# A change to a kernel

A Trainium2 kernel in raw Bass. Each change is traced through the code before it is run; then its result is given, and at the end why.

## The inputs

From the reference program:

~~~python
D_MODEL = 1024
BATCH = 1
SEQ = 1024
DEPTH = 1
DEC_BATCH = 1
DEC_SEQ = 32
PAST_LEN = 256
CHUNK = 64
A_HEADS = 8
A_DK = 128
A_DV = 128
A_WIDTH = A_HEADS * A_DK
POOL_WINDOWS = (2, 4, 8, 16)
POOL_GROUPS = 4
POOL_GDIM = 128
B_WIDTH = POOL_GROUPS * POOL_GDIM
POOL_BUF = max(POOL_WINDOWS) - 1
D_FF = 2816
PLE_DIM = 256
IN_WIDTH = 4 * A_WIDTH + B_WIDTH + 2 * D_MODEL
IN_SPLITS = (A_WIDTH, 2 * A_WIDTH, 3 * A_WIDTH, 4 * A_WIDTH,
             4 * A_WIDTH + B_WIDTH, 4 * A_WIDTH + B_WIDTH + D_MODEL)
N_NORMS = 8
EPS = 1e-6
kernel_name = 'hgrn2_pool_macaron_streaming_step'
_drawn_inputs = setup_inputs
def setup_inputs(seed: int = 0) -> dict:
    key = jax.random.key(seed)
    ks = jax.random.split(key, 24)
    def nrm(k, shape, scale):
        return jax.random.normal(k, shape, jnp.float32) * scale
    return {
        'x_prompt': nrm(ks[0], (BATCH, SEQ, D_MODEL), 1.0),
        'x_sample': nrm(ks[1], (DEC_BATCH, DEC_SEQ, D_MODEL), 1.0),
        'p_prompt': nrm(ks[2], (DEPTH, BATCH, SEQ, PLE_DIM), 1.0),
        'p_sample': nrm(ks[3], (DEPTH, DEC_BATCH, DEC_SEQ, PLE_DIM), 1.0),
        'state_hgrn': nrm(ks[4], (DEPTH, DEC_BATCH, A_HEADS, A_DK, A_DV), 0.5),
        'state_pool': nrm(ks[5], (DEPTH, DEC_BATCH, POOL_BUF, B_WIDTH), 1.0),
        'norm_gains': 1.0 + nrm(ks[6], (DEPTH, N_NORMS, D_MODEL), 0.02),
        'lb_logits': nrm(ks[7], (DEPTH + 1, A_WIDTH), 0.1),
        'w_ffn1_gu': nrm(ks[8], (DEPTH, D_MODEL, 2 * D_FF), D_MODEL ** -0.5),
        'w_ffn1_down': nrm(ks[9], (DEPTH, D_FF, D_MODEL), D_FF ** -0.5),
        'w_in': nrm(ks[10], (DEPTH, D_MODEL, IN_WIDTH), D_MODEL ** -0.5),
        'a_gnorm': 1.0 + nrm(ks[11], (DEPTH, A_DV), 0.02),
        'w_a_up': nrm(ks[12], (DEPTH, A_WIDTH, D_MODEL), A_WIDTH ** -0.5),
        'w_pool': nrm(ks[13], (DEPTH, POOL_GROUPS, POOL_GDIM, POOL_GDIM), POOL_GDIM ** -0.5),
        'pool_scale': 1.0 + nrm(ks[14], (DEPTH, B_WIDTH), 0.1),
        'w_b_up': nrm(ks[15], (DEPTH, B_WIDTH, D_MODEL), B_WIDTH ** -0.5),
        'w_out': nrm(ks[16], (DEPTH, D_MODEL, D_MODEL), D_MODEL ** -0.5),
        'w_ffn2_gu': nrm(ks[17], (DEPTH, D_MODEL, 2 * D_FF), D_MODEL ** -0.5),
        'w_ffn2_down': nrm(ks[18], (DEPTH, D_FF, D_MODEL), D_FF ** -0.5),
        'w_ple_proj': nrm(ks[19], (DEPTH, PLE_DIM, D_MODEL), PLE_DIM ** -0.5),
        'w_ple_gate': nrm(ks[20], (DEPTH, D_MODEL, D_MODEL), D_MODEL ** -0.5),
    }
def setup_inputs(seed=0):
    import zlib
    import numpy as np
    out = dict(_drawn_inputs(seed))
    spreads = {}
    factors = {}
    for name, (base, spread) in spreads.items():
        noise = np.random.default_rng([zlib.crc32(name.encode()), seed]).standard_normal(out[name].shape)
        drawn = base * np.exp(spread * noise) if base else spread * noise
        out[name] = __import__('jax').numpy.asarray(drawn.astype(out[name].dtype))
    for name, factor in factors.items():
        out[name] = (out[name] * factor).astype(out[name].dtype)
    return out
~~~

## The kernel

This version passes the check below. Parts that the changes do not touch are left out, as marked.

~~~python
from contextlib import ExitStack
import concourse.bass as bass
from concourse import mybir
ALU = mybir.AluOpType
ACT = mybir.ActivationFunctionType
F32 = mybir.dt.float32
F16 = mybir.dt.float16
BF16 = mybir.dt.bfloat16
U8 = mybir.dt.uint8
AX_X = mybir.AxisListType.X
P = 128
D_MODEL, SEQ, DEC_SEQ, D_FF = 1024, 1024, 32, 2816
HEADS, DK = 8, 128
POOL_WINDOWS, POOL_BUF = (2, 4, 8, 16), 15
# ... lines 15 to 21 left out
N = T // G
# ... lines 23 to 126 left out
GATE_BUFS = 4
# ... lines 128 to 130 left out
def y_adds(q, m, g):
    tiles = [(m2, g2) for _, _, _, m2, g2 in y_tiles(q)]
    before = tiles[:tiles.index((m, g)) + 1]
    return q * (KD - 1) * G + sum(m2 > 0 for m2, _ in before)
# ... lines 135 to 139 left out
class Plan:
    def __init__(self):
        uses = [0] * 8
        unit, ready, sums, his, plain, used, first = 0, 0, 0, 0, 0, 0, 0
# ... lines 144 to 148 left out
        for name in ORDER:
# ... lines 150 to 153 left out
            for n in group:
                s, turns = STAGES[n], turns_of(n)
                self.base[n] = list(uses)
                self.unit0[n], self.ready0[n], self.load0[n] = unit, ready, list(loads)
# ... lines 158 to 161 left out
                ready += prepared_of(n)
# ... lines 163 to 182 left out
            ready += ready_step * (turns - 1)
# ... lines 184 to 218 left out
    def product(self, name, p, k, e):
        banks = pair_banks(name)
        b = banks[k][e]
        order = [n for n in range(PRODUCTS) if b in banks[n]]
        return b, p * len(order) + (self.base[name][b] + order.index(k))
# ... lines 224 to 241 left out
        b, uses = self.job(name, i, jobs_of(name, kind).index((t, G - 1)))
        return b, uses + 1
    def raw_freed(self, name, p, u):
# ... lines 245 to 248 left out
        return "ready", p * self.ready_step[name] + (self.ready0[name] + (4 if u == 2 else 7))
    def slots_freed(self, name):
# ... lines 251 to 257 left out
        freed[self.slot(name, F_SLOT)] = "ready", p * self.ready_step[name] + (self.ready0[name] + 6)
        for k in range(PRODUCTS):
            b, uses = self.product(name, p, k, 1)
# ... lines 261 to 288 left out
def build(nc, xT, pT, weights, cols, lbT, consts, masks, inv_count, state_in, pool_in,
          out_x, out_states, out_pools):
    plan = Plan()
    with ExitStack() as ctx:
# ... lines 293 to 301 left out
        u1 = sb("u1", [P, TP], F32)
        cst = sb("cst", [P, 2 * P], F32)
# ... lines 304 to 311 left out
        bank = [ctx.enter_context(nc.psum_tensor(f"bank{b}", [P, 512], F32)) for b in range(8)]
        ident, ones = cst[:, 0:P], cst[:, P:2 * P]
# ... lines 314 to 417 left out
        def ssq(g):
            return u1[:, g * N:(g + 1) * N]
# ... lines 420 to 474 left out
        x_loaded = [[sem(f"x_loaded{g}_{n}") for n in range(SQUARE_PARTS)] for g in range(G)]
# ... lines 476 to 552 left out
        def freed_sem(b):
            return {None: unit_used, "sums": wsum_ready, "ready": unit_ready, "scaled": scaled}[b] if b not in range(8) else bank_full[b]
        @block.sync
        def _(sp):
# ... lines 557 to 593 left out
            def load_folds(name, f, j, k):
                b, uses = plan.product(name, DOWN_PAIRS * j - 1, k, 1) if j else plan.product(
# ... lines 596 to 601 left out
            for name in ORDER:
# ... lines 603 to 669 left out
                for q in (0, 2):
                    if name == Y_STAGES[q][1]:
                        pairs = Y_STAGES[q][0]
                        for k in (2, 3, 4):
                            b, uses = plan.product(pairs, STAGES[pairs]["pairs"] - 1, k, 1)
# ... lines 675 to 686 left out
        def _(pool):
# ... lines 688 to 691 left out
            def pair(name, p):
                kh = kh_of(name, p) if isinstance(p, int) else KH
                a, b, c, d = (raw(plan.slot(name, u), kh) for u in range(RAWS))
                f = raw(plan.slot(name, F_SLOT), kh)
                tmp = wtmp[:, 0, 0:kh * P]
                sums, his = plan.sum0[name], plan.hi0[name]
                def whi(k):
                    pool.wait_ge(whi_ready, p * PRODUCTS + (his + k + 1))
                def lo(k):
                    whi(k)
                    slot = plan.slot(name, OP_SLOT + k)
                    nc.gpsimd.tensor_tensor(low(slot, kh), weight_source(name, k, kh), high(slot, kh), ALU.subtract)\
                        .then_inc(unit_ready, 1)
                def summed(out, in0, in1, op):
                    nc.gpsimd.tensor_tensor(out, in0, in1, op).then_inc(wsum_ready, 1)
                pool.wait_ge(scaled, p * RAWS + (sums + 4))
                if isinstance(p, int) and p == 0:
                    if plan.ready0[name]:
                        pool.wait_ge(unit_ready, plan.ready0[name])
                    freed = plan.slots_before(name).get(plan.slot(name, F_SLOT))
                    if freed is not None:
                        pool.wait_ge(freed_sem(freed[0]), freed[1])
                else:
                    pool.wait_ge(whi_ready, p * PRODUCTS + (his - PRODUCTS + 6))
                    pool.wait_ge(unit_ready, p * plan.ready_step[name] + plan.ready0[name])
                summed(tmp, c, d, ALU.add)
                pool.wait_ge(wsum_ready, p * RAWS + (sums + 1))
                summed(f, tmp, a, ALU.subtract)
                lo(0)
                lo(1)
                pool.wait_ge(wsum_ready, p * RAWS + (sums + 2))
                lo(2)
                summed(c, a, c, ALU.subtract)
                pool.wait_ge(wsum_ready, p * RAWS + (sums + 3))
                lo(3)
                lo(4)
                pool.wait_ge(unit_ready, p * plan.ready_step[name] + (plan.ready0[name] + 3))
                summed(f, b, f, ALU.subtract)
                pool.wait_ge(wsum_ready, p * RAWS + (sums + 4))
                lo(5)
                lo(6)
            def pads():
                last = "ffn1_last"
                b, uses = plan.job(last, 0, G * len(STAGES[last]["ks"]) - 1)
                pool.wait_ge(bank_full[b], uses + 1)
                pool.wait_ge(norm_full, CALLS.index(("pre", 1, 2)) + 1)
                for a in (V[:, T:TP], Q[:, T:TP], K_[:, T:TP], att):
                    nc.gpsimd.memset(a, 0.0).then_inc(pads_set, 1)
                nc.gpsimd.memset(smask, 1.0).then_inc(pads_set, 1)
                pool.wait_ge(pads_set, 5)
                nc.gpsimd.memset(smask.rearrange("p (c t) -> p c t", t=C)[:, :, 0], 0.0).then_inc(pads_set, 1)
            for name in ORDER:
                s = STAGES[name]
                if name in BESIDE:
                    continue
                if "pairs" in s:
                    beside = [n for n in ORDER if BESIDE.get(n) == name]
                    if "passes" in s:
                        for p in range(s["pairs"]):
                            pair(name, p)
                        continue
                    if name == "heads":
                        pads()
                    pair(name, 0)
                    for n in beside:
                        for u in range(units_of(n)):
                            split(n, 0, u)
                    with pool.Fori(1, s["pairs"]) as p:
                        pair(name, p)
                        for n in beside:
                            for u in range(units_of(n)):
                                split(n, p, u)
                    continue
                if s["turns"] >= 3:
                    with pool.Fori(0, s["turns"]) as i:
                        for u in range(s["units"]):
                            split(name, i, u)
                else:
                    for i in range(s["turns"]):
                        for u in range(s["units"]):
                            split(name, i, u)
        @block.tensor
        def _(pe):
            def take(b, uses):
                if not (isinstance(uses, int) and uses == 0):
                    pe.wait_ge(bank_read[b], uses)
            def turn(name, i, kind, rhs, ready=None, hooks=None, order=None, ts=None):
                s = STAGES[name]
                starts = [sum(s["ks"][:t]) for t in range(len(s["ks"]))]
                seen = set()
                for pos, (t, g) in enumerate(jobs_of(name, kind)):
                    if ts and t not in ts:
                        continue
                    b, uses = plan.job(name, i, pos)
                    take(b, uses)
                    for k in range(s["ks"][t]):
                        if ready:
                            ready(i, t, g, pos, k)
                        u, q = divmod(starts[order[t] if order else t] + k, UT)
                        if u not in seen:
                            seen.add(u)
                            pe.wait_ge(unit_ready, i * plan.ready_step[name] + (plan.ready0[name] + u + 1))
                        slot = plan.slot(name, u)
                        whi = ring[:, slot, q * P:(q + 1) * P]
                        wlo = ring[:, slot, (UT + q) * P:(UT + q + 1) * P]
                        out = bank[b][:, 0:N]
                        end = k == s["ks"][t] - 1
                        nc.tensor.matmul(out, whi, rhs(t, k, g, 0), start=(k == 0), stop=False)
                        nc.tensor.matmul(out, whi, rhs(t, k, g, 1), start=False, stop=False)
                        mm = nc.tensor.matmul(out, wlo, rhs(t, k, g, 0), start=False, stop=end)
                        if end:
                            mm.then_inc(bank_full[b], 1)
                        elif g == G - 1 and q == UT - 1:
                            mm.then_inc(unit_used, 1)
                        if not end and hooks and (pos, k) in hooks:
                            for f in hooks[(pos, k)]:
                                f()
# ... lines 809 to 821 stand in the diff
                        if e == 0:
                            pe.wait_ge(unit_ready, p * plan.ready_step[name] + (plan.ready0[name] + k + 1))
                        out = bank[b][:, 0:N]
                        for kk in range(kh):
                            whi = ring[:, slot, kk * P:(kk + 1) * P]
                            wlo = ring[:, slot, (UT + kk) * P:(UT + kk + 1) * P]
                            xhi, xlo = (rhs(k, e, kk, w) for w in range(2))
                            end = kk == kh - 1
                            nc.tensor.matmul(out, whi, xhi, start=(kk == 0 and fresh(name, k)), stop=False,
                                             skip_group_check=True)
                            nc.tensor.matmul(out, whi, xlo, start=False, stop=False, skip_group_check=True)
                            mm = nc.tensor.matmul(out, wlo, xhi, start=False, stop=end, skip_group_check=True)
                        mm.then_inc(bank_full[b], 1)
                        for f in (hooks or {}).get((k, e), []):
                            f()
            def norm(c):
                what, n, g = CALLS[c]
                if c >= 2:
                    what2, n2, g2 = CALLS[c - 2]
                    if what2 == "pre":
                        pe.wait_ge(hfull_ready, PARTS * (G * n2 + g2 + 1))
                    else:
                        pe.wait_ge(x_updated, count_before(UPDATE_PARTS, n2, g2) + UPDATE_PARTS[n2])
                if c < 2:
                    for k in range(KD):
                        if k % (KD // SQUARE_PARTS) == 0:
                            pe.wait_ge(own_squares, SQUARE_PARTS * g + k // (KD // SQUARE_PARTS) + 1)
                        mm = nc.tensor.matmul(rinv(c), ones, hq(0, g)[:, k, :], start=(k == 0), stop=(k == KD - 1))
                    mm.then_inc(norm_full, 1)
                    return
                if what == "pre":
                    pe.wait_ge(sums_ready, G * n + g - 1)
                else:
                    pe.wait_ge(ysq_added, y_adds(n, KD - 1, g))
                nc.tensor.matmul(rinv(c), ones, ssq(g), start=True, stop=True).then_inc(norm_full, 1)
            def hid_rhs(base):
                return lambda t, k, g, w: hid[:, base + k, g, w * N:(w + 1) * N]
            def h_wait(p):
                def ready(i, t, g, pos, k):
                    if isinstance(i, int) and i == 0 and t == 0 and k % PART == 0:
                        pe.wait_ge(h_ready, PARTS * (G * p + g) + k // PART + 1)
                return ready
            def t_wait(p):
                def ready(k, e):
                    if k in (2, 3, 4, 6):
                        n = {2: 2, 3: 3, 4: 1, 6: 4}[k]
                        pe.wait_ge(t_ready, 8 * p + T_ORDER[p].index(n) * 2 + e + 1)
                return ready
            def up(f, hooks):
# ... lines 871 to 877 stand in the diff
                name, last = f"ffn{f + 1}_down", f"ffn{f + 1}_last"
                for p in range(STAGES[name]["pairs"]):
                    j, mp = divmod(p, DOWN_PAIRS)
                    def ready(k, e, j=j, mp=mp):
                        if mp + k + e == 0:
                            pe.wait_ge(hidden_ready, 48 * f + 4 + 2 * min(2 * KH * (j + 1), KF))
                        if mp + e == 0 and k in t_loaded:
                            pe.wait_ge(t_loaded[k], 16 * (PASSES * f + j + 1))
                    def rhs(k, e, kk, w, j=j):
                        if k in t_loaded:
                            return ops[:, e, k, kk, w * N:(w + 1) * N]
                        return hid[:, 2 * KH * j + 2 * kk + (k > 0), 2 * e + (k == 5), w * N:(w + 1) * N]
                    pair(name, p, ready, rhs=rhs)
                turn(last, 0, "G", hid_rhs(0), None, hooks)
            def calls(*cs):
                return [lambda c=c: norm(c) for c in cs]
            def piece(head, kind, r, fill):
                b, uses = plan.piece(head, kind, r)
                take(b, uses)
                fill(b).then_inc(bank_full[b], 1)
            def head_transposes(head, kind, src):
                for r, (j0, j1) in enumerate(TOK_TILES):
                    def fill(b, j0=j0, j1=j1):
                        for j in range(j0, j1):
                            w = min(P, TP - j * P)
                            last = nc.tensor.transpose(bank[b][0:w, (j - j0) * P:(j - j0 + 1) * P],
                                                       src[:, j * P:j * P + w], ident)
                        return last
                    piece(head, kind, r, fill)
            def score_part(kind, kk, qq, c):
                keys, queries = kk[:, c * C:(c + 1) * C], qq[:, c * C:(c + 1) * C]
                if kind == "L32":
                    return keys[:, 0:32], queries[:, 32:C]
                if kind == "L16":
                    return keys, queries.rearrange("p (b t) -> p b t", b=2)[:, :, 16:32]
                return keys, queries
            def head_scores(head, kind, kk, qq):
                wide = C if kind == "D16" else 32
                for r, (c0, c1) in enumerate([(0, PT), (PT, NC)]):
                    def fill(b, c0=c0, c1=c1):
                        for c in range(c0, c1):
                            h0, at = C * (c % 2), (c - c0) // 2 * wide
                            keys, queries = score_part(kind, kk, qq, c)
                            out = bank[b][h0:h0 + keys.shape[1], at:at + wide]
                            if kind == "L16":
                                out = out.rearrange("p (b t) -> p b t", b=2)
                            last = nc.tensor.matmul(out, keys, queries, start=True, stop=True)
                        return last
                    piece(head, kind, r, fill)
            def head_updates(head, rs):
                banks = [plan.piece(head, "P", r) for r in rs]
                for b, uses in banks:
                    take(b, uses)
                for n in range(len(P_CHUNKS[rs[0]])):
                    for r, (b, _) in zip(rs, banks):
                        c = P_CHUNKS[r][n]
                        h0, j = C * (c % 2), c // 2
                        mm = nc.tensor.matmul(bank[b][:, n * P:(n + 1) * P],
                                              ktok[h0:h0 + C, j * P:(j + 1) * P],
                                              vtok[h0:h0 + C, j * P:(j + 1) * P], start=True, stop=True)
                        if n == len(P_CHUNKS[r]) - 1:
                            mm.then_inc(bank_full[b], 1)
            def head_outputs(head):
                pe.wait_ge(chain_ready, head + 1)
                for r, (j0, j1) in enumerate(O_PAIRS):
                    def fill(b, j0=j0, j1=j1):
                        for j in range(j0, j1):
                            w = min(P, TP - j * P)
                            nc.tensor.matmul(bank[b][0:w, (j - j0) * P:(j - j0 + 1) * P], att[0:w, j * P:j * P + w],
                                             vtok[0:w, j * P:(j + 1) * P],
                                             start=(j == j0), stop=True, skip_group_check=True)
                        for c in range(max(2 * j0, 1), min(2 * j1, NC)):
                            h0, n = C * (c % 2), c // 2 - j0
                            last = nc.tensor.matmul(bank[b][h0:h0 + C, n * P:(n + 1) * P],
                                                    W[5][:, c * C:(c + 1) * C], Sn(c - 1 if c < PT else S_IN),
                                                    start=False, stop=True, skip_group_check=True)
                        return last
                    piece(head, "O", r, fill)
            def output_transposes(turn_head, head):
                for r in range(len(O_PAIRS)):
# ... lines 958 to 969 left out
            def values(h):
# ... lines 971 to 974 left out
                for k in (3, 6):
                    for e in range(2):
                        b, uses = plan.product("heads", h * 2 - 3, k, e)
# ... lines 978 to 1004 left out
            def head_pairs(h, ready=None):
                for a in range(2):
                    pair("heads", h * 2 + (a - 2), None if a else ready, head_hooks(h)[a])
            head_pairs(1, t_wait(1))
# ... lines 1009 to 1023 left out
            pair("gates", 0, None, {(1, 1): [lambda: output_transposes(HEADS, HEADS - 1)]})
# ... lines 1025 to 1027 left out
            with pe.Fori(1, KD) as i:
                pair("gates", i)
# ... lines 1030 to 1048 left out
        def _(act):
# ... lines 1050 to 1053 left out
            act.dma_start(cst[:], consts).then_inc(ones_loaded, 16)
# ... lines 1055 to 1096 left out
            def silus(f, ns):
                pairs = [pos for pos, (t, _) in enumerate(jobs_of(UPS[f][0], "G")) if t % 2 == 0]
# ... lines 1099 to 1129 left out
            def silu_pair(f, p, e):
                name = UPS[f][1]
                for k in (1, 5):
                    b, uses = plan.product(name, p, k, e)
# ... lines 1134 to 1140 left out
            def product_before(name, i):
                def freed(k):
                    b, uses = plan.product(name, i, k, 1)
# ... lines 1144 to 1233 left out
            def odd_high_half(f, kk, m, tiles):
# ... lines 1235 to 1238 left out
                if isinstance(kk, int) and kk == FOLDS - 1:
                    b, uses = plan.product(UPS[f][1], KF - 3, 1, 1)
# ... lines 1241 to 1265 left out
            def square_y(q, m, g, src, scale=1.0):
                if m == 0:
                    return nc.scalar.activation(ssq(g), src, ACT.Square, scale=scale)
# ... lines 1269 to 1428 left out
            def chained(name, p, k, e):
                b, uses = plan.product(name, p, k, e)
# ... lines 1431 to 1437 left out
            def sums_read(name, p, *ks):
                for k in ks:
                    for e in range(2):
                        b, uses = plan.product(name, p, k, e)
# ... lines 1442 to 1449 left out
            def orows(head):
                for r, (j0, j1) in enumerate(O_PAIRS):
                    b, _ = plan.piece(head, "O", r)
# ... lines 1453 to 1494 left out
            def by_tokens(head, kind, dst):
                for r, (j0, j1) in enumerate(TOK_TILES):
                    wait_piece(head, kind, r)
                    b, _ = plan.piece(head, kind, r)
# ... lines 1499 to 1504 left out
            def osquares(head):
                for r, (j0, j1) in enumerate(O_PAIRS):
                    wait_piece(head, "O", r)
                    b, _ = plan.piece(head, "O", r)
# ... lines 1509 to 1631 left out
            def u_copy(j, p, e):
# ... lines 1633 to 1640 left out
                act.wait_ge(bank_read[b], plan.product("heads", p, 5, e)[1] + 1)
# ... lines 1642 to 1709 left out
            def y_gain(n):
                _, _, _, m, g = y_tiles(3)[n]
                y = hidv[:, Y0 + m, g, :]
                nc.scalar.activation(y, y, ACT.Copy, scale=gain(7, m))
            def gate_sigmoids(ns):
                for n in ns:
                    name, i, pos, m, g = y_tiles(3)[n]
                    ba, uses_a = plan.job(name, i, pos - 1)
                    if n >= GATE_BUFS:
                        _, _, _, m2, g2 = y_tiles(3)[n - GATE_BUFS]
# ... lines 1720 to 1812 left out
        def _(dve):
# ... lines 1814 to 1827 left out
            def square_sum(p, g):
# ... lines 1829 to 1832 left out
                V_.tensor_tensor(ssq(g), sq[:, 0, :], sq[:, 1, :], ALU.add).then_inc(sums_ready, 1)
# ... lines 1834 to 1860 left out
            def add_square(q, m, g):
                if m:
# ... lines 1863 to 1866 left out
                    V_.tensor_tensor(ssq(g), ssq(g), square_buf(q, n), ALU.add).then_inc(ysq_added, 1)
# ... lines 1868 to 1885 left out
            def down(q):
                before, last = seam_tiles(q)
                def add(ts):
                    for *_, m, g in ts:
# ... lines 1890 to 1980 left out
            def pair(f, p, odd, between={}):
                name = UPS[f][1]
                def tile(k, e, partial=None):
                    if partial is not None:
                        b, uses = plan.product(name, p, partial, e)
                        dve.wait_ge(bank_read[b], uses + 1)
                    b, uses = plan.product(name, p, k, e)
# ... lines 1988 to 2022 left out
                for e in range(2):
                    dve.wait_ge(silu_ready, p * 2 + (2 * STAGES[name]["pairs"] * f + e + 1))
                    b, uses = plan.product(name, p, 6, e)
# ... lines 2026 to 2042 left out
            def up(f, between=None):
                p = 2 * f
                if f == 0:
# ... lines 2046 to 2051 left out
                    pair(f, 0, False, {2: lambda: t_block(p, (4,)), 4: lambda: t_lows(p, 4)})
                else:
# ... lines 2054 to 2062 left out
                    pair(f, 0, False, {0: lambda: t_lows(p, 3), 1: lambda: t_lows(p, 1), 2: lambda: t_block(p, (4,)),
# ... lines 2064 to 2074 left out
                pair(f, 1, True, run(even(1, 1)))
                pair(f, 2, False, run(odd(2, 1)))
                pair(f, 3, True, run(even(3, 2)))
                pair(f, 4, False, run(odd(4, 2) + [(0, even_sum, 0, first_fold), (5, even_low_half, 0, first_fold)]))
                pair(f, 5, True, run(even(5, 3) + [(2, odd_sum, 0, 3, first_fold), (2, odd_sum, 0, 2, first_fold),
                                                   (4, odd_sum, 0, 4, first_fold), (5, odd_low_half, 0, 1, first_fold),
                                                   (5, odd_low_half, 0, 2, first_fold)]))
                pair(f, 6, False, run(odd(6, 3)))
                with dve.Fori(4, KF // 2 - 2) as j:
                    pair(f, j * 2 - 1, True, run(even(j * 2 - 1, j)))
                    pair(f, j * 2, False, run(odd(j * 2, j)))
                pair(f, KF - 5, True, run(even(KF - 5, FOLDS - 2)))
                pair(f, KF - 4, False, run(odd(KF - 4, FOLDS - 2)))
                pair(f, KF - 3, True, run(even(KF - 3, FOLDS - 1, 1)))
# ... lines 2089 to 2115 left out
            def down_pairs(q):
# ... lines 2117 to 2119 left out
                for p in range(pairs):
                    j, mp = divmod(p, DOWN_PAIRS)
                    def tile(k, e, partial=None):
                        if partial is not None:
                            b, uses = plan.product(name, p, partial, e)
                            dve.wait_ge(bank_read[b], uses + 1)
                        b, uses = plan.product(name, p, k, e)
# ... lines 2127 to 2135 left out
                    for e in range(2):
                        if p:
                            b, uses = plan.product(name, p - 1, 5, e)
# ... lines 2139 to 2175 left out
                    if j:
                        for n, ks in enumerate(((1, 5), (4, 6))):
                            for k in ks:
                                for e in range(2):
                                    b, uses = plan.product(name, p, k, e)
# ... lines 2181 to 2189 left out
            def silu(t, dst, g, n):
                b, _ = plan.head0_job(t, g)
# ... lines 2192 to 2194 left out
            def chain_sum(name, p, k, e, before, dst):
                b, uses = plan.product(name, p, before, e)
                dve.wait_ge(bank_read[b], uses + 1)
                b, uses = plan.product(name, p, k, e)
# ... lines 2199 to 2213 left out
            def own_sums(name, p, *ks):
                for k in ks:
                    for e in range(2):
                        b, uses = plan.product(name, p, k, e)
# ... lines 2218 to 2473 left out
            def gated(m, t, g, s):
                if g % 2 and t == 0:
                    b, uses = plan.product("gates", m, 5, g // 2)
# ... lines 2477 to 2583 left out
            def gated_add(n):
                *_, m, g = y_tiles(3)[n]
                add_square(3, m, g)
            def gated_products(ns):
                for n in ns:
                    gated_product(n)
                    *_, m, g = y_tiles(3)[n]
# ... lines 2591 to 2601 left out
def kernel(x_prompt, x_sample, p_prompt, p_sample, state_hgrn, state_pool, norm_gains, lb_logits,
# ... lines 2603 to 2656 left out
    cols = np.concatenate([by_partition(norm_gains[0]), by_partition(a_gnorm[0]), by_partition(pool_scale[0]),
                           np.full((P, 1), EPS, f32), np.ones((P, 1), f32)], axis=1)
# ... lines 2659 to 2662 left out
    count = np.array([[1.0 / min(w, n + 1) for n in range(16)] for w in POOL_WINDOWS], f32)
    arrays = {
# ... lines 2665 to 2669 left out
        "consts": np.concatenate([np.eye(P, dtype=f32), np.ones((P, P), f32)], axis=1),
        "masks": masks,
        "inv_count": np.ascontiguousarray(np.broadcast_to(count, (P, 4, 16))),
# ... lines 2673 to 2688 left out
~~~

## The check

Each version is built for the chip and then run in the instruction-level simulator with its race detector on. The run must end, and the outputs must be finite and agree with the reference within bounds. A version can fail by a data race, a semaphore race, a deadlock, NaN or inf, wrong values, a read of memory that it has not written, or a refusal by the build. The simulator fills memory that was never written with NaN and refuses most reads of bytes that still belong to an earlier tile.

## Change 1, to the kernel above

~~~diff
--- before.py
+++ after.py
@@ -809,13 +809,20 @@
                     if hooks and (pos, None) in hooks:
                         for f in hooks[(pos, None)]:
                             f()
-            def pair(name, p, ready=None, hooks=None, rhs=None):
+            def keep_warm(name, p, k, count):
+                b, uses = plan.product(name, p, k, 0)
+                take(b, uses)
+                for _ in range(count):
+                    nc.tensor.matmul(bank[b][:, 0:N], ones, ssq(0), start=True, stop=True)
+            def pair(name, p, ready=None, hooks=None, rhs=None, warm={}):
                 kh = kh_of(name, p) if isinstance(p, int) else KH
                 rhs = rhs or (lambda k, e, kk, w: ops[:, e, k, kk, w * N:(w + 1) * N])
                 for k in range(PRODUCTS):
                     slot = plan.slot(name, OP_SLOT + k)
                     for e in range(2):
                         b, uses = plan.product(name, p, k, e)
+                        if (k, e) in warm:
+                            keep_warm(name, p, *warm[k, e])
                         if ready:
                             ready(k, e)
                         take(b, uses)
@@ -871,7 +878,7 @@
                 first, rest = UPS[f]
                 p = 2 * f
                 turn(first, 0, "G", lambda t, k, g, w: h_tile(p, g, k, w), h_wait(p), hooks)
-                pair(rest, 0, t_wait(p))
+                pair(rest, 0, t_wait(p), warm={(0, 1): (2, 8), (3, 0): (4, 12)})
                 with pe.Fori(1, STAGES[rest]["pairs"]) as i:
                     pair(rest, i)
             def down(f, hooks):
~~~

### Trace

1. Hunks.
- Hunk 1 adds `keep_warm` on PE. It takes the bank of product `(p, k, 0)`, waits through `take` on `bank_read[b]`, and issues `count` fp32 matmuls into `bank[b][:, 0:N]`. These read `ones` (`cst[:, P:2P]`) and `ssq(0)` (`u1[:, 0:N]`) and increment no semaphore. `pair` gains `warm`, which is called before `ready(k, e)`.
- Hunk 2 applies it to the first pair (p = 0) of `rest` in `up(f)`, for f = 0 and 1: 8 matmuls at (0,1) into product 2's bank, and 12 at (3,0) into product 4's bank.

2. Legality. `norm` holds `matmul(rinv(c), ones, ssq(g), start=True, stop=True)`. The new operands are fp32 SBUF, with [128,128] stationary and [128,N] moving. The output is PSUM and N columns wide, which the 512-column bank holds for every product. Nothing is allocated, and no semaphore count moves. Each dummy matmul is a closed group.

3. Can the early `take` deadlock? The PE order is (0,0), warm on bank(2,0), (0,1), (1,0), (1,1), (2,0), (2,1), warm on bank(4,0), (3,0), (3,1), (4,0). The wait is `bank_read[b] >= uses`, with `uses = base + order.index(k)` at p = 0. It hangs if (0,1), (1,0) or (1,1) used bank(2,0), or if (3,0) or (3,1) used bank(4,0), because the awaited read would then depend on a matmul behind the wait. `pair_banks` is left out, so this cannot be settled here.

4. Do the dummies destroy a partial sum? The real first matmul uses `start=(kk == 0 and fresh(name, k))`, so some products accumulate onto an earlier one. The Trainium skill, PSUM — Partial Sum Buffer, states that a start matmul clears the written-bits of the bank and overwrites its columns. If product 2 or 4 is not fresh, its base is replaced by column sums of `ssq(0)`, and the values are wrong. If it is fresh, `start=True` overwrites the junk, since matmuls complete in program order on PE. `fresh` is left out.

5. Is `ssq(0)` written before the first dummy, f = 0? `CALLS` 0 and 1 take the `c < 2` branch and read `hq(0, g)`, not `ssq`. The test `pe.wait_ge(sums_ready, G * n + g - 1)` gives 1 for n = 0, g = 2. The first `square_sum` therefore writes `ssq(2)`, and with four token groups (the indices `2 * e + (k == 5)` and `g // 2` suggest G = 4) the second writes `ssq(3)`. The printed writers of `ssq(0)` are `square_sum(p, 0)` for n ≥ 1, `square_y` at m = 0 and `add_square`. All of them follow the first up stage: `square_y` needs down outputs, and pre-norm n = 1 follows the update of x. By the printed lines, `u1[:, 0:N]` has no writer before `up(0)` reaches `pair(rest, 0)`. Other views of `u1` may lie in the omitted lines, for example `hq`, `rinv` or `square_buf`. `rinv` is a matmul output, so it is PSUM, and the other two are not shown.

6. Consequence of step 5. The first of the 8 dummies at (0,1), f = 0, streams unwritten bytes as its moving operand. The simulator holds NaN there. The matmul sums them over partitions and writes NaN into `bank[b][:, 0:N]`. A fresh product 2 would overwrite that NaN before any evacuation, so the outputs could stay finite. The read itself still touches memory the kernel has not written, which the check lists as a failure. This happens on every schedule.

7. Races on `ssq(0)`. Suppose an omitted line did write `u1[:, 0:N]` earlier. `keep_warm` waits only on `bank_read[b]`, not on `sums_ready` or `ysq_added`. For f = 1, `ssq(0)` was written by `square_sum(2, 0)`, and PE waited for it in `norm` before the turn consumed `h_tile`, so that read is ordered after its write. The next printed writer is ACT's `square_y` at m = 0. It reads down outputs, signalled by `bank_full` on matmuls later in PE order than the dummies, so it lands after them. The printed writers give no race.

8. `ones`. `cst` is loaded with `ones_loaded`, and `norm(0)` reads `ones` earlier on PE. The turn's `h_ready` waits depend on that norm's result, so the load has landed before the dummies run.

9. Bank conflict. After `take` and the turn's `h_ready` waits, earlier readers of bank b are done. The next reader waits on `bank_full[b]` from the real product, which is behind the dummies in PE order. No other engine is in the bank in between.

10. Weighing. The early wait (step 3) and the overwritten base (step 4) rest on omitted lines. The read of `ssq(0)` at f = 0 follows from the printed ones: the first two norms bypass `ssq`, and the semaphore count shows that `ssq(2)` is the first group written. The forecast is a read of never-written SBUF at the first dummy matmul in `up(0)`. A report of NaN is the next most likely form, and a pass needs an unprinted earlier writer of `u1[:, 0:N]`.

Verdict before the run: it reads memory that it has not written, or goes out of bounds (chance of passing: 27 in 100).

### Result

The version read memory that it had not written, or went out of bounds.

~~~text
RuntimeError: Attempt to read data for sbuf tensor u1 (id: 11) accessed memory that's uninitialized
~~~

## Trying a fix

Steps 5 and 6 found it: tensor u1 in the message is the store behind `ssq(0)`, unwritten when the first dummy of `up(0)` reads it. The moving operand must already be loaded; `cst` is, and its 256 columns are nearly N.

~~~diff
--- before.py
+++ after.py
@@ -814,5 +814,5 @@
                 take(b, uses)
                 for _ in range(count):
-                    nc.tensor.matmul(bank[b][:, 0:N], ones, ssq(0), start=True, stop=True)
+                    nc.tensor.matmul(bank[b][:, 0:2 * P], ones, cst[:, 0:2 * P], start=True, stop=True)
             def pair(name, p, ready=None, hooks=None, rhs=None, warm={}):
                 kh = kh_of(name, p) if isinstance(p, int) else KH
~~~

One DMA fills all of `cst`, and `norm(0)` already reads its `ones` half earlier on PE, so the dummies read loaded, finite data that no printed line rewrites. The 256 output columns fit the bank. The first fault may have hidden others: the early `take` could deadlock, or product 2 or 4 may not be fresh and lose its base. Both rest on lines left out; a pass is somewhat more likely. Chance of passing: 64 in 100.

The patched version passed the check.

The run confirms that loaded constants cure the read, with the warm-up hunk kept; the patched version was not run on a chip. It adds no wait and gives up no part of the change, though the moving length no longer follows N. "nearly N" in the cause is a guess, since `G` and `T` are set in left-out lines. The first dummy of `up(0)` is likely too: the message names no instruction.

## Why change 1 failed

To this check a filler matmul is still a read: each byte of its operands needs a writer ordered before it, even when its result is meant to be discarded. `keep_warm` waits only on `bank_read[b]`, which says nothing of `ssq(0)`. Before the change, `norm` read `ssq(g)` only after `sums_ready` or `ysq_added`.

On a chip (not run), likely only the checker objects. The Trainium skill, PSUM — Partial Sum Buffer, states that a start matmul overwrites its output. The simulator pass with junk in those banks implies that products 2 and 4 begin with `start` true, although `fresh` is not printed.

The trace in hindsight. Step 5 decided it, and its count holds: G * 0 + 2 - 1 = 1. It rested on left-out lines (`CALLS`, `hq`, `square_buf`), and its guess of G = 4 mattered only for `ssq(3)`. The NaN that step 6 has the matmul write into the bank never arose, because the read was refused. The patched version keeps the same `take` and still writes junk with `start=True`, so in the simulator the hang of step 3 and the lost partial sum of step 4 are both absent. The writer order in step 7 rested on left-out lines and stays untested, since the patched version no longer reads `ssq(0)` there.

To carry over. When filler matmuls are added to keep TensorE busy, find the first writer of each operand's exact byte range before the earliest call. A scratch slice that similar code reads later may still be unwritten at that point, while an already loaded constant tile is not.
